# A change to a kernel

A Trainium2 kernel in raw Bass. Each change is traced through the code before it is run; then its result is given, and at the end why.

## The inputs

From the reference program:

~~~python
D_MODEL = 1024
BATCH = 1
SEQ = 256
DEPTH = 2
N_EVEN = (DEPTH + 1) // 2
N_ODD = DEPTH // 2
EPS = 1e-6
GDN_HEADS = D_MODEL // 256
GDN_DK = 128
GDN_DV = 128
GDN_CONV = 4
GDN_CHUNK = 64
SB_HEADS = D_MODEL // 128
SB_DH = 64
SB_BLOCK = 128
RET_HEADS = D_MODEL // 256
RET_DK = 256
RET_DV = 512
RET_CHUNK = 128
ROPE_BASE = 10000.0
FFN_HIDDEN = ((8 * D_MODEL // 3 + 255) // 256) * 256
GDN_QK = GDN_HEADS * GDN_DK
GDN_VW = GDN_HEADS * GDN_DV
SB_W = SB_HEADS * SB_DH
HYB_SPLITS = (GDN_QK, GDN_QK, GDN_VW, GDN_VW, GDN_HEADS, GDN_HEADS, SB_W, SB_W, SB_W)
HYB_IN = sum(HYB_SPLITS)
CONV_CH = 2 * GDN_QK + GDN_VW
MIX_W = GDN_VW + SB_W
RET_QK = RET_HEADS * RET_DK
RET_VW = RET_HEADS * RET_DV
RET_SPLITS = (RET_QK, RET_QK, RET_VW, RET_VW)
RET_IN = sum(RET_SPLITS)
MIX_WIDTH = D_MODEL
LRU_WIDTH = MIX_WIDTH // 2
LRU_BLOCKS = 8
LRU_BLOCK_DIM = LRU_WIDTH // LRU_BLOCKS
CONV_WIDTH = 4
LRU_C = 8.0
N_HEADS = 8
HEAD_DIM = (MIX_WIDTH - LRU_WIDTH) // N_HEADS
def setup_inputs(seed=0):
    out = dict(first_inputs(seed))
    for name, value in second_inputs(seed + 1).items():
        if name != "x":
            out[name + "_2"] = value
    return out
def setup_inputs(seed=0):
    import zlib
    import numpy as np
    out = dict(_drawn_inputs(seed))
    spreads = {}
    factors = {'sb_q_norm': 4.908,
     'sb_k_norm': 5.047,
     'lru_ba_2': 24.877,
     'lru_bx_2': 8.0,
     'cmp_pos_k_2': 33.556,
     'cmpk_b1_2': 50.342,
     'cmpk_b2_2': 64.0,
     'cmp_pos_v_2': 4.536,
     'cmpv_b1_2': 6.725,
     'cmpv_b2_2': 4.46,
     'gn_lru_g_2': 5.456,
     'gn_nsa_g_2': 5.116}
    for name, (base, spread) in spreads.items():
        noise = np.random.default_rng([zlib.crc32(name.encode()), seed]).standard_normal(out[name].shape)
        drawn = base * np.exp(spread * noise) if base else spread * noise
        out[name] = __import__('jax').numpy.asarray(drawn.astype(out[name].dtype))
    for name, factor in factors.items():
        out[name] = (out[name] * factor).astype(out[name].dtype)
    return out
~~~

## The kernel

This version passes the check below. Parts that the changes do not touch are left out, as marked.

~~~python
from contextlib import ExitStack
import numpy as np
import concourse.bass as bass
from concourse import mybir
F32 = mybir.dt.float32
F32R = mybir.dt.float32r
U32 = mybir.dt.uint32
ALU = mybir.AluOpType
AF = mybir.ActivationFunctionType
AX = mybir.AxisListType
P = 128
T = 256
# ... lines 13 to 16 left out
EPS = 1e-6
# ... lines 18 to 30 left out
    at = 0
# ... lines 32 to 50 left out
class Signal:
    def __init__(self, handle):
        self.handle, self.value, self.at, self.known = handle, 0, {}, False
    def up(self, name=None):
        self.value += 1
        if name is not None:
            self.mark(name)
        return self.handle, 1
    def mark(self, name):
        if self.known:
            assert self.at[name] == self.value, (name, self.at[name], self.value)
        self.at[name] = self.value
# ... lines 63 to 72 left out
    def then_inc(self, *a):
        return self
# ... lines 75 to 114 left out
class Room:
    def __init__(self, buf, spans):
        self.buf, self.spans = buf, [[a, b] for a, b in spans]
    def get(self, n, shape=None):
        for s in self.spans:
            if s[1] - s[0] >= n:
                v = self.buf[:, s[0]:s[0] + n]
                s[0] += n
                if shape:
                    names = "abcd"[:len(shape)]
                    v = v.rearrange(f"p ({' '.join(names)}) -> p {' '.join(names)}", **dict(zip(names, shape)))
                return v
        raise MemoryError(f"{n} words: {self.spans}")
    def mark(self):
        return [s[0] for s in self.spans]
# ... lines 130 to 132 left out
def bc(v, shape):
    return v.to_broadcast(list(shape))
# ... lines 135 to 138 left out
def program(nc, dr, out):
# ... lines 140 to 142 left out
    at = [nc.sbuf_base + (-nc.sbuf_base) % 32]
# ... lines 144 to 163 left out
    small_v = place("small", 144)
    o_keep = at[0]
    keepm, keepr = place("keep", 1024), place("keep_r", 1024, F32R, o_keep)
# ... lines 167 to 170 left out
    PS = ctx.enter_context(nc.psum_tensor("psum", [P, 8, 512], F32))
# ... lines 172 to 175 left out
    ident, ones, iota, tri = (cst0[:, quarter(i)] for i in range(4))
    cact, epsc = small_v[:, 132:140], small_v[:, 140:141]
    gmat = gmem.rearrange("p (t e) -> p t e", t=T)
    def bank(i, k=1):
        return PS[:, i, :] if k == 1 else PS[:, i:i + k, :]
    def top(i):
        return gmem[:, 32768 - 1024 * (i + 1):32768 - 1024 * i]
    def col(name, i=0, n=1):
        a = COL[name][0] + i
        return cols[:, a:a + n]
    def row(name, a=0, n=None):
# ... lines 187 to 197 left out
    ADDED = (7, 9)
    added = set()
# ... lines 200 to 255 left out
    X = Trio("main", sem)
    N = Trio("norm", sem)
    C = Trio("conv", sem)
    G = Trio("gdn", sem)
    K = Trio("stick", sem)
    A = Trio("ada", sem)
    R = Trio("ret", sem)
    S = Trio("nsa", sem)
    L = Trio("lru", sem)
    Q = Trio("route", sem)
    Z = Trio("spread", sem)
# ... lines 267 to 270 left out
    start_in, hyb_in, sh_in, rows_in = sem("start_in"), sem("hyb_in"), sem("sh_in"), sem("rows_in")
    col_in, x_in = sem("col_in"), sem("x_in")
    mod_in, nm1_in, ret_in = sem("mod_in"), sem("nm1_in"), sem("ret_in")
    cmp_in, lru_in, att_in, ln1_in, sub_in, ln2_in, xs_out = (
        [sem(f"{n}{l}") for l in range(2)] for n in ("cmp_in", "lru_in", "att_in", "ln1_in", "sub_in", "ln2_in", "xs_out"))
# ... lines 276 to 279 left out
    M = Room(gmem, [(0, 32768 - 4096)])
    con = M.get(11 * 128, (11, 128))
    maskneg, sbmask, negtri, negones = (con[:, i, :] for i in range(4))
    alog, dtb, gdnn, sbq, sbk = M.get(4), M.get(4), M.get(128), M.get(64), M.get(64)
# ... lines 284 to 286 left out
    qkv = [M.get(1024, (4, 256)) for _ in range(3)]
    gate = M.get(1024, (2, 512))
# ... lines 289 to 295 stand in the diff
    M.back(m1)
    sk_qT, sk_kT = M.get(1024, (4, 256)), M.get(1024, (4, 256))
    sk_aT = M.get(3072, (8, 384))
    sk_ta, sk_sp = (v.rearrange("p a n -> p (a n)")[:, 0:768].rearrange("p (h t) -> p h t", h=2) for v in sqkv[0:2])
# ... lines 300 to 312 left out
    M = Room(gmem, [(2 * FM * 256, 32768 - 10240)])
# ... lines 314 to 317 left out
    M = Room(gmem, [(0, 32768 - 10240)])
# ... lines 319 to 337 left out
    M = Room(gmem, [(0, 32768)])
    M.get(3200)
    btok, b2v = M.get(280), M.get(128)
    al = [alr[:, 0:1024].rearrange("p (h s) -> p h s", h=8), alr[:, 1024:3072].rearrange("p (h s) -> p h s", h=8)]
    ident_r = alr[:, 3072:3200]
    ccon = M.get(246)
# ... lines 344 to 350 stand in the diff
    gl, xc = M.get(1024, (4, 256)), M.get(1024, (4, 256))
    ra, ri, av = M.get(1024, (4, 256)), M.get(1024, (4, 256)), M.get(1024, (4, 256))
    a2 = lcb.rearrange("p m t -> p (m t)")[:, 0:1024].rearrange("p (m t) -> p m t", m=4)
# ... lines 354 to 360 stand in the diff
    cscm = M.get(512)
# ... lines 362 to 372 left out
    M = Room(gmem, [(16384, 32768)])
# ... lines 374 to 376 left out
    keep = keepm.rearrange("p (j t) -> p j t", j=4)
# ... lines 378 to 409 left out
    both = [v for i in range(68) for v in spread_[i:i + 1] + (pick + rest)[i:i + 1]]
# ... lines 411 to 418 left out
    def order(s):
# ... lines 420 to 433 left out
        for i in range(4):
            s["gate_rows"](i)
            bg.run(3)
            if i in (1, 2):
                s["gab_rows"](i - 1)
        bg.finish()
        bg.add(s["gdn"]())
        for i, (m, q) in enumerate(SECOND):
# ... lines 442 to 444 left out
        stick = s["stick"]()
        for c in range(3):
# ... lines 447 to 460 stand in the diff
        bg.finish()
# ... lines 462 to 585 left out
    def mod_dst(m):
        return mod_rows[m // 2][0][:, 512 * (m % 2):512 * (m % 2) + 512]
    def mod_bank(m):
        return FIRST.index((m, 0)) // 4 % 2 if m < 4 else m % 2
# ... lines 590 to 595 left out
    def tensor_program(pe):
        n_unit = [0]
        drained = {}
        def claim(*banks):
            for b in banks:
                if b in drained:
                    pe.wait_ge(*drained.pop(b))
        def mm(o, pairs, first=True, final=True, skip=False):
            for i, (a, b) in enumerate(pairs):
                ins = pe.matmul(o, a, b, start=first and i == 0, stop=final and i == len(pairs) - 1,
                                skip_group_check=skip)
            return ins
# ... lines 608 to 651 left out
        def out_last(b, c_of, ks, sig):
            pair = [(k, *next_unit()) for k in ks]
            for a in range(2):
                for k, j, hi, lo in pair:
                    for n in range(2):
                        e = slice(512 * n, 512 * n + 512)
# ... lines 658 to 662 left out
                    elif k == ks[1]:
# ... lines 664 to 672 left out
        def first_sums():
            pass
        def modulate(m, q):
            j = n_unit[0]
# ... lines 677 to 687 stand in the diff
            pe.wait_ge(raw_in[j % NRAW], 16 * (j // NRAW + 1))
            mm(bank(b), [(bc(cact[:, 2 * q + k:2 * q + k + 1], [P, P]), raws[j % NRAW][:, k * 512:(k + 1) * 512])
# ... lines 690 to 695 stand in the diff
            else:
                busy(3, 2)
# ... lines 698 to 726 left out
        def gate_rows(i):
# ... lines 728 to 732 left out
        def gab_rows(step):
# ... lines 734 to 744 left out
        def stick_rows(c, i):
# ... lines 746 to 748 left out
            for a in range(2):
                drained[a] = X.act["sqkv", c, a]
        def gdn():
# ... lines 752 to 874 left out
        def stick():
# ... lines 876 to 882 stand in the diff
                    drained[2 + a] = (K.dve, K.act)[a]["t", c, a]
# ... lines 884 to 886 left out
            for g0 in range(0, 8, 2):
                claim(2, 3)
                for j in range(2):
                    hh = g0 + j
                    r = slice(64 * (hh % 2), 64 * (hh % 2) + 64)
# ... lines 892 to 909 left out
            pe.wait_ge(*X.act["sqkv", 2, 1])
# ... lines 911 to 921 left out
        def hybrid_turn(g):
            pe.wait_ge(*(K.act["o", 1] if g else G.dve["done"]))
# ... lines 924 to 1041 left out
        def mix_col(l, i):
# ... lines 1043 to 1046 left out
            drained[b] = X.act["col", l, i]
# ... lines 1048 to 1053 left out
        def mix_conv(l, m):
            pass
        def cmp_hidden(l):
# ... lines 1057 to 1071 stand in the diff
            claim(4, 5, 6, 7)
            pe.wait_ge(lru_in[l], 16)
            pe.wait_ge(*L.dve["xc", l])
            for j in range(2):
# ... lines 1076 to 1081 left out
        def lru_step(l):
            pass
        def cmp_scores(l):
            claim(6)
            pe.wait_ge(*S.act["kc", l])
            pe.wait_ge(*X.act["col", l, 11])
# ... lines 1088 to 1255 left out
        def peer_v(l, e):
# ... lines 1257 to 1264 left out
            for a in range(2):
                for n in range(2):
                    v = slice(n * 512, (n + 1) * 512)
                    ins = mm3(bank(2 * a + n), [(ccr[:, c, 0, quarter(a)], ccr[:, c, 1, quarter(a)], hi[:, v], lo[:, v])],
                              e == 0, e == NEXP - 1, True)
            ins.then_inc(*W.pe.up(j))
        def peer_end(l):
# ... lines 1272 to 1278 stand in the diff
               "mix_start": mix_start, "mix_col": mix_col, "mix_rows": mix_rows, "mix_conv": mix_conv,
               "cmp_hidden": cmp_hidden, "cmp_out": cmp_out, "cmp_scores": cmp_scores, "cmp_turn": cmp_turn,
# ... lines 1281 to 1287 left out
    def scalar_program(act):
        ahead = Ahead()
        def f(o, a, func, **k):
            return act.activation(o, a, func, **k)
# ... lines 1292 to 1307 left out
        def done():
            return W.pe[ahead.unit]
# ... lines 1310 to 1312 left out
        def inverse_root(T_, name, v):
            act.wait_ge(*T_.dve[name, "var"])
            f(v, v, AF.Ln).then_inc(*T_.act.up())
            act.wait_ge(*T_.act.now)
            f(v, v, AF.Exp, scale=-0.5).then_inc(*T_.act.up((name, "root")))
# ... lines 1318 to 1328 left out
        def prologue():
            act.wait_ge(col_in, 16)
            f(cact, col("c", 0, 8), AF.Silu).then_inc(*X.act.up("cact"))
            split(0)
            softplus(L, "lam", lam8, lamt)
        def first_sums():
            act.wait_ge(x_in, 16)
            for a in range(2):
                f(hy_h[:, a, :], x[:, a, :], AF.Square,
                  accum_out=small_v[:, 2 + a:3 + a]).then_inc(*N.act.up(("hyb", "sq", a)))
# ... lines 1339 to 1343 left out
        def ada_norm(tag):
            h = norms[tag][0]
            ss = small_v[:, 0:2]
# ... lines 1347 to 1369 left out
        def gate_rows(i):
# ... lines 1371 to 1378 left out
        def gab_rows(step):
            pass
        def stick_rows(c, i):
# ... lines 1382 to 1386 left out
        def gdn():
# ... lines 1388 to 1391 left out
            for i in range(4):
                c, j = i // 2, i % 2
                act.wait_ge(*C.act["silu", c])
                f(gsq[i].rearrange("p h t -> p (h t)"), qkv[c][:, 2 * j:2 * j + 2, :].rearrange("p a t -> p (a t)"),
                  AF.Square).then_inc(*G.act.up(("sq", i)))
            yield
            nea = small_v[:, 32:36]
            act.wait_ge(hyb_in, 112)
            f(nea, alog, AF.Exp).then_inc(*G.act.up("nea"))
            softplus(G, "dt", g_, small_v[:, 0:32])
            for i in range(4):
                tmp = gsq[i].rearrange("p h t -> p (h t)")
                act.wait_ge(*G.pe["sq", i])
                f(tmp, bank(4 + i), AF.Ln, bias=epsc).then_inc(*G.act.up())
                act.wait_ge(*G.act.now)
                f(tmp, tmp, AF.Exp, scale=-0.5).then_inc(*G.act.up(("root", i)))
# ... lines 1408 to 1440 left out
            for a in range(2):
                act.wait_ge(*G.act["o", a])
                f(ET[a], oab[:, a, 0:512].rearrange("p (h e) -> p h e", h=4), AF.Square).then_inc(*G.act.up(("osq", a)))
            inverse_root(G, "o", small_v[:, 36:44])
            for a in range(2):
                yield
        def levels(a):
            for lv in range(7):
# ... lines 1449 to 1453 left out
                f(Xm[a], heads4(bank(4 + 2 * a)), AF.Copy).then_inc(*G.act.up(("Xm", a, lv)))
# ... lines 1455 to 1468 stand in the diff
                act.wait_ge(*K.pe["t", c, 1])
                f(dst[:, :, 128:256], bank(3).rearrange("p (k t) -> p k t", k=4), AF.Copy).then_inc(*K.act.up(("t", c, 1)))
            yield
            for g0 in range(0, 8, 2):
# ... lines 1473 to 1480 left out
                f(sk_ta, sk_ta, AF.Ln, bias=1.0).then_inc(*K.act.up(("ln", g0)))
# ... lines 1482 to 1485 left out
                f(sk_aT[:, g0:g0 + 2, :], sk_aT[:, g0:g0 + 2, :], AF.Exp).then_inc(*K.act.up(("a", g0)))
# ... lines 1487 to 1507 left out
        def ffn_in(l, m, i):
# ... lines 1509 to 1511 left out
            if i:
# ... lines 1513 to 1516 left out
                act.wait_ge(*done())
# ... lines 1518 to 1537 left out
        def ret_v(n, i):
            split()
            if i == 3:
                act.wait_ge(*done())
                for a in range(2):
                    f(rv[:, a, n * 512:(n + 1) * 512], bank(2 * (n % 2) + a), AF.Copy).then_inc(*X.act.up(("rv", n, a)))
        def ret_products():
            ss = small_v[:, 0:8]
            for hh in range(4):
                for a in range(2):
# ... lines 1548 to 1551 left out
                    f(rob[a][:, e], bank(b), AF.Square,
                      accum_out=ss[:, 4 * a + hh:4 * a + hh + 1]).then_inc(*R.act.up(("sq", hh, a)))
                    yield
        def ret_g(n, i):
            split()
            if i == 3:
                act.wait_ge(*done())
# ... lines 1559 to 1574 left out
        def mix_col(l, i):
# ... lines 1576 to 1580 left out
            act.wait_ge(*done())
            for j in range(i - 3 if i == 15 else i - 1, i + 1):
                c = MIX_COLS[j]
                src = bank(j // 2 % 2)[:, 256 * (j % 2):256 * (j % 2) + 256]
                bias = col(f"bin{l}", c)
                if c < 4:
                    f(lcb[:, c, 3:259], src, AF.Identity, bias=bias).then_inc(*X.act.up(("col", l, j)))
                elif c < 8:
                    f(gl[:, c - 4, :], src, AF.Gelu_apprx_tanh, bias=bias).then_inc(*X.act.up(("col", l, j)))
                elif c < 12:
                    f(nqT[:, c - 8, :], src, AF.Identity, bias=qb8[:, 4 * l + c - 8:4 * l + c - 7],
                      scale=0.125).then_inc(*X.act.up(("col", l, j)))
                else:
                    f(kv[:, c - 12, :], src, AF.Identity, bias=bias).then_inc(*X.act.up(("col", l, j)))
        def mix_rows(l, i):
            split()
# ... lines 1597 to 1611 stand in the diff
            for g in range(2):
                r = slice(64 * g, 64 * g + 64)
                f(kcT[r, g, :], bank(6)[r, 0:15], AF.Identity, bias=col(f"b2k{l}")[r]).then_inc(*S.act.up(("kc", l) if g else None))
        def lru_gates(l):
            f(my, x, AF.Copy, scale=ALPHA).then_inc(*X.act.up(("my", l)))
        def lru_decay(l):
            for j, (dst, bias) in enumerate(((ra, "ba"), (ri, "bx"))):
                act.wait_ge(*L.pe["r", l, j])
                for m in range(4):
                    f(dst[:, m, :], PS[:, 4 + 2 * j + m // 2, 256 * (m % 2):256 * (m % 2) + 256], AF.Sigmoid,
                      bias=col(f"{bias}{l}", m)).then_inc(*L.act.up(("r", l, j) if m == 3 else None))
            act.wait_ge(*X.dve["vtok", l, 1])
            f(gates, vtok[:, :, 256:280], AF.Sigmoid).then_inc(*S.act.up(("gates", l)))
        def lru_powers(l):
# ... lines 1626 to 1629 left out
            f(a2, av, AF.Square).then_inc(*L.act.up(("a2", l)))
# ... lines 1631 to 1635 left out
        def lru_y(l):
            act.wait_ge(*L.dve["y", l])
            f(xr[:, 0, 0:4, :], gl, AF.Copy).then_inc(*L.act.up(("hi", l)))
            f(ra, gl, AF.Square).then_inc(*L.act.up(("sq", l)))
# ... lines 1640 to 1724 left out
        def spread(l, a):
            act.wait_ge(*Q.dve["keep", l, a])
            for i in range(34):
                if i < 32:
# ... lines 1729 to 1733 left out
                    for j in range(4):
                        tk = 128 * a + 4 * i + j
                        f(ohaf[:, g, j, :], iota, AF.Square, bias=keep[:, 1, tk:tk + 1]).then_inc(*Z.act.up())
                    act.wait_ge(*Z.act.now)
                    f(oha[:, g, :, :], ohaf[:, g, :, :], AF.Relu, scale=-1.0,
                      bias=1.0).then_inc(*Z.act.up(("oh", l, a, i)))
# ... lines 1740 to 1753 left out
        def peer_u(l, e):
# ... lines 1755 to 1757 left out
            act.wait_ge(*done())
# ... lines 1759 to 1762 left out
            f(gel[e % NGEL], bank(e % 3)[:, 0:256], AF.Gelu_apprx_tanh).then_inc(*X.act.up(("gelu", l, e)))
# ... lines 1764 to 1776 left out
            if e == NEXP - 8:
                act.preload_act_table(AF.Sqrt)
# ... lines 1779 to 1785 stand in the diff
               "mix_start": mix_start, "mix_col": mix_col, "mix_rows": mix_rows, "mix_conv": mix_conv,
               "cmp_hidden": cmp_hidden, "cmp_out": cmp_out, "cmp_scores": cmp_scores, "cmp_turn": cmp_turn,
# ... lines 1788 to 1794 left out
    def vector_program(dve):
        ahead = Ahead()
        def ts(o, a, s1, s2, op0, op1=None):
            if op1 is None:
                return dve.tensor_scalar(o, a, s1, None, op0)
            return dve.tensor_scalar(o, a, s1, s2, op0, op1)
        def tt(o, a, b, op):
            return dve.tensor_tensor(o, a, b, op)
        def stt(o, a, s, b, op0, op1):
            return dve.scalar_tensor_tensor(out=o, in0=a, scalar=s, in1=b, op0=op0, op1=op1)
        def own(T_):
            dve.wait_ge(*T_.dve.now)
# ... lines 1807 to 1824 left out
        def done():
            return W.pe[ahead.unit]
# ... lines 1827 to 1831 left out
        def root(T_, name, v, scale, eps):
            own(T_)
            ts(v, v, scale, eps, ALU.mult, ALU.add).then_inc(*T_.dve.up((name, "var")))
            dve.wait_ge(*T_.act[name, "root"])
            dve.reciprocal(v, v).then_inc(*T_.dve.up((name, "rstd")))
        def inverse_root(T_, name, v, scale, eps):
            own(T_)
            ts(v, v, scale, eps, ALU.mult, ALU.add).then_inc(*T_.dve.up((name, "var")))
            dve.wait_ge(*T_.act[name, "root"])
        def newton(T_, name, y, v, t):
# ... lines 1842 to 1844 left out
            ts(y.bitcast(U32), t.bitcast(U32), -1.0, float(0x5f3759df), ALU.mult, ALU.add).then_inc(*T_.dve.up())
            for i in range(3):
# ... lines 1847 to 1849 left out
                stt(t, t, -0.5, v, ALU.mult, ALU.mult).then_inc(*T_.dve.up())
                own(T_)
                stt(y, t, 1.5, y, ALU.add, ALU.mult).then_inc(*T_.dve.up(name if i == 2 else None))
        def softplus(T_, name, v, tmp):
# ... lines 1854 to 1856 left out
            stt(a, v, -1.0, v, ALU.mult, ALU.max).then_inc(*T_.dve.up((name, "abs")))
            dve.wait_ge(*T_.act[name, "exp"])
            ts(w, a, 1.0, None, ALU.add).then_inc(*T_.dve.up((name, "w")))
            dve.wait_ge(*T_.act[name, "ln"])
            ts(w, w, -1.0, None, ALU.add).then_inc(*T_.dve.up())
            own(T_)
            ts(m, w, 0.0, None, ALU.is_equal).then_inc(*T_.dve.up())
# ... lines 1864 to 1874 left out
            stt(v, v, 0.0, q, ALU.max, ALU.add).then_inc(*T_.dve.up((name, "sp")))
# ... lines 1876 to 1880 left out
        def prologue():
            dve.wait_ge(start_in, 16)
            dve.wait_ge(col_in, 16)
            ts(epsc, ones[:, 0:1], EPS, None, ALU.mult).then_inc(*G.dve.up("epsc"))
# ... lines 1885 to 1887 left out
            for l in range(2):
                ts(lam8[:, 4 * l:4 * l + 4], col(f"lam{l}", 0, 4), -1.0, None, ALU.mult).then_inc(*L.dve.up())
                ts(qb8[:, 4 * l:4 * l + 4], col(f"bin{l}", 8, 4), 0.125, None, ALU.mult).then_inc(*L.dve.up())
            softplus(L, "lam", lam8, lamt)
            own(L)
            ts(lam8, lam8, -8.0, None, ALU.mult).then_inc(*L.dve.up("lam"))
        def first_sums():
            v, t, y = (small_v[:, i:i + 2] for i in (2, 4, 0))
            dve.wait_ge(*N.act["hyb", "sq", 1])
            ts(v, v, 1.0 / D, EPS, ALU.mult, ALU.add).then_inc(*N.dve.up())
            newton(N, ("hyb", "rstd"), y, v, t)
        def modulate(m, q):
# ... lines 1900 to 1902 left out
                split()
# ... lines 1904 to 1925 stand in the diff
                    stt(d, d, 1.0, hy_nm[:, 512 * (m - 2):512 * (m - 2) + 512], ALU.add,
                        ALU.mult).then_inc(*X.dve.up(("aa", m - 2)))
                    e = slice(512 * (m - 2), 512 * (m - 2) + 512)
                    own(X)
                    own(N)
                    for a in range(2):
                        stt(hy_h[:, a, e], x[:, a, e], small_v[:, a:a + 1], hy_aa[:, e], ALU.mult,
                            ALU.mult).then_inc(*N.dve.up())
                if m in (0, 1):
                    e = slice(512 * m, 512 * m + 512)
                    own(X)
                    own(N)
                    for a in range(2):
# ... lines 1939 to 1944 stand in the diff
        def ada_norm(tag):
            h, sh, aa = norms[tag]
            ss = small_v[:, 0:2]
# ... lines 1948 to 1957 left out
            for a in range(2):
                v = ss[:, a:a + 1]
                dve.wait_ge(*N.act[tag, "sq", a])
                ts(v, v, 1.0 / D, EPS, ALU.mult, ALU.add).then_inc(*N.dve.up((tag, "var", a)))
# ... lines 1962 to 1965 left out
                for g in range(2):
                    e = slice(512 * g, 512 * g + 512)
                    stt(h[:, a, e], h[:, a, e], v, sh[:, e], ALU.mult, ALU.add).then_inc(*N.dve.up((tag, "h", a, g)))
# ... lines 1969 to 1978 left out
        def conv(c):
            dve.wait_ge(*X.act["qkv", 2 * c + 1])
            own(C)
            for m in range(4):
                d = qkv[c][:, m, :]
                for j in range(4):
                    wc = col("hconv", j * 12 + c * 4 + m)
                    s = hy_cb[c][:, m, j:j + 256]
                    if j == 0:
                        ts(d, s, wc, None, ALU.mult).then_inc(*C.dve.up())
                    else:
                        own(C)
                        stt(d, s, wc, d, ALU.mult, ALU.add).then_inc(*C.dve.up(("cv", c) if m == j == 3 else None))
# ... lines 1992 to 1994 left out
        def gate_rows(i):
# ... lines 1996 to 1999 left out
        def gab_rows(step):
# ... lines 2001 to 2006 left out
        def stick_rows(c, i):
            split()
        def gdn():
# ... lines 2010 to 2019 left out
            for i in range(4):
                f = (128.0 ** -0.5, 1.0)[i // 2]
                tmp = gsq[i].rearrange("p h t -> p (h t)")
# ... lines 2023 to 2079 left out
            ss = small_v[:, 36:44]
            for a in range(2):
                dve.wait_ge(*G.act["osq", a])
                dve.tensor_reduce(ss[:, 4 * a:4 * a + 4], ET[a], AX.X, ALU.add).then_inc(*G.dve.up())
            inverse_root(G, "o", ss, 1.0 / 128, EPS)
            for a in range(2):
                o4 = oab[:, a, 0:512].rearrange("p (h e) -> p h e", h=4)
                own(G)
                tt(o4, o4, bc(ss[:, 4 * a:4 * a + 4].unsqueeze(2), [P, 4, 128]), ALU.mult).then_inc(*G.dve.up())
                own(G)
                tt(o4, o4, bc(gdnn.unsqueeze(1), [P, 4, 128]), ALU.mult).then_inc(*G.dve.up())
                own(G)
                tt(oab[:, a, 0:512], oab[:, a, 0:512], gate[:, a, :],
                   ALU.mult).then_inc(*G.dve.up("done" if a else None))
# ... lines 2094 to 2121 left out
                yield
        def stick():
# ... lines 2124 to 2143 stand in the diff
                dve.tensor_copy(dst[:, :, 0:128], bank(2).rearrange("p (k t) -> p k t", k=4)).then_inc(*K.dve.up(("t", c, 0)))
            yield
            mk = bc(sbmask.unsqueeze(1), [P, 2, 128])
            z = PS[:, 2:4, 0:384]
            for g0 in range(0, 8, 2):
                yield
                dve.wait_ge(*K.act["ln", g0])
                stt(sk_sp, z, 0.0, sk_ta, ALU.max, ALU.add).then_inc(*K.dve.up())
# ... lines 2152 to 2157 left out
                av_ = sk_aT[:, g0:g0 + 2, :]
                dve.wait_ge(*K.pe["later", g0])
                ts(av_, z, 0.0, None, ALU.min).then_inc(*K.dve.up(("min", g0)))
# ... lines 2161 to 2167 left out
        def hybrid_turn(g):
# ... lines 2169 to 2174 left out
            stt(top(2), top(2), 1.0, nf0, ALU.add, ALU.mult).then_inc(*X.dve.up())
        def residual(name, gt, tmp):
            ahead.step()
            for a in range(2):
                dve.wait_ge(*(done() if a else X.pe["half", name]))
                for n in range(2):
# ... lines 2181 to 2183 left out
                    tt(tmp[:, a, e], bank(b), gt[:, e], ALU.mult).then_inc(*X.dve.up())
                    own(X)
                    key = (name, i) if isinstance(name, str) else (*name, i)
                    tt(x[:, a, e], x[:, a, e], tmp[:, a, e], ALU.add).then_inc(*X.dve.up(key))
# ... lines 2188 to 2192 left out
        def mods(part):
            own_b, acc = bias_of[part], acc_of[part]
# ... lines 2195 to 2275 left out
        def ret_products():
            for hh in range(4):
                for a in range(2):
                    e = slice(512 * hh, 512 * hh + 512)
                    yield
                    dve.wait_ge(*R.act["sq", hh, a])
# ... lines 2282 to 2285 left out
        def ret_turn():
            ss = small_v[:, 0:8]
# ... lines 2288 to 2312 left out
        def mix_rows(l, i):
            split()
            if i == 2:
                dve.wait_ge(att_in[l], 48)
                dve.wait_ge(*done())
                for a in range(2):
                    tt(vtok[:, a, :], bank(2 + a)[:, 0:280], btok, ALU.add).then_inc(*X.dve.up(("vtok", l, a)))
        def mix_conv(l, m):
            d = xc[:, m, :]
            dve.wait_ge(*X.act["col", l, 2 + m])
            dve.wait_ge(*zeroed[l, "pad"])
            for j in range(4):
                s, wc = lcb[:, m, j:j + 256], col(f"conv{l}", j * 4 + m)
                if j == 0:
                    ts(d, s, wc, col(f"convb{l}", m), ALU.mult, ALU.add).then_inc(*L.dve.up())
                else:
                    own(L)
                    stt(d, s, wc, d, ALU.mult, ALU.add).then_inc(*L.dve.up(("xc", l) if m == j == 3 else None))
        def cmp_hidden(l):
            pass
        def cmp_out(l):
            dve.wait_ge(cmp_in[l], 64)
            dve.wait_ge(*S.pe["kv", l])
            dve.wait_ge(*S.act["kc", l])
            tt(vct, bank(6)[:, 128:256], b2v, ALU.add).then_inc(*S.dve.up(("vc", l)))
            own(S)
            tt(vcb, bc(vct.rearrange("p (g e) -> p g e", g=2).unsqueeze(2), [P, 2, 4, 64]),
               bc(rmask.unsqueeze(1).unsqueeze(3), [P, 2, 4, 64]), ALU.mult).then_inc(*S.dve.up(("vcb", l)))
        def lru_gates(l):
            pass
        def lru_decay(l):
            dve.wait_ge(*L.act["r", l, 0])
            tt(ra, ra, bc(lam8[:, 4 * l:4 * l + 4].unsqueeze(2), [P, 4, 256]), ALU.mult).then_inc(*L.dve.up(("ra", l)))
# ... lines 2346 to 2349 left out
        def lru_input(l):
            dve.wait_ge(*L.act["a2", l])
            stt(ra, a2, 1.0, ra, ALU.add, ALU.mult).then_inc(*L.dve.up(("u2", l)))
# ... lines 2353 to 2360 left out
        def lru_y(l):
            dve.wait_ge(*X.act["col", l, 15])
# ... lines 2363 to 2367 left out
        def lru_norm(l):
            dve.wait_ge(*L.pe["ss", l])
            ts(rt[:, 0:2], bank(5)[:, 0:2], 1.0 / 512, LN_EPS, ALU.mult, ALU.add).then_inc(*L.dve.up(("ss", l)))
            newton(L, ("rms", l), rn[:, 0:2], rt[:, 0:2], rt[:, 2:4])
        def cmp_scores(l):
# ... lines 2373 to 2382 left out
            dve.tensor_reduce(mx, e, AX.X, ALU.max).then_inc(*S.dve.up())
            own(S)
            tt(e, e, bc(mx.unsqueeze(3), [P, 2, 8, 15]), ALU.subtract).then_inc(*S.dve.up(("d", l)))
        def cmp_weights(l):
# ... lines 2387 to 2389 left out
            dve.tensor_reduce(sm_, e, AX.X, ALU.add).then_inc(*S.dve.up())
# ... lines 2391 to 2396 left out
            tt(inv, inv, bc(cmpv.unsqueeze(2), [P, 2, 8]), ALU.mult).then_inc(*S.dve.up())
            own(S)
            tt(e, e, bc(inv.unsqueeze(3), [P, 2, 8, 15]), ALU.mult).then_inc(*S.dve.up(("p", l)))
# ... lines 2400 to 2419 left out
        def att_values(l, st):
# ... lines 2421 to 2425 left out
            tmp = nscr.rearrange("p (h e) -> p h e", h=8)
# ... lines 2427 to 2531 left out
        def router(l, a):
# ... lines 2533 to 2593 left out
            ts(slot[:, 1, :], slot[:, 1, :], -1.0, None, ALU.mult).then_inc(*Q.dve.up(("slot", l, a)))
# ... lines 2595 to 2651 left out
                halve(l, e + 1)
                split()
# ... lines 2654 to 2660 stand in the diff
               "mix_start": mix_start, "mix_col": mix_col, "mix_rows": mix_rows, "mix_conv": mix_conv,
               "cmp_hidden": cmp_hidden, "cmp_out": cmp_out, "cmp_scores": cmp_scores, "cmp_turn": cmp_turn,
# ... lines 2663 to 2669 left out
    def sync_program(sp):
        n_load = [0]
        def load():
            j = n_load[0]
            n_load[0] += 1
            if j >= NU:
                return
            if j >= NRAW:
                k = j - NRAW
                sp.wait_ge(*(X.dve["used", k] if k in added else (W.pe if k in plain else W.dve)[k]))
            src, n = units[j]
            sp.dma_start(raws[j % NRAW][:, 0:n], src).then_inc(raw_in[j % NRAW], 16)
# ... lines 2682 to 2707 left out
    def pool_program(pool):
        def load(dst, src, s):
            pool.dma_start(dst, src).then_inc(s, 16)
# ... lines 2711 to 2725 left out
        def aux(part):
            load(top(5 if part == 0 else 8), row("nm1" if part == 0 else "nf1"), nm1_in)
            for n in MOD_PARTS[part]:
                if n - MOD_PARTS[part][0] >= 2:
                    pool.wait_ge(*A.dve["bias", n - 2])
# ... lines 2731 to 2734 left out
                load(bias_of[part][0:1, n % 2, :], dr["rows"][o:o + 512].unsqueeze(0), bias_in[n % 2])
                for q in range(4):
# ... lines 2737 to 2739 left out
                    load(aux_of[part][:, u % NAUX, :], dr["ada_w"][of, m, q], aux_in[u % NAUX])
# ... lines 2741 to 2746 left out
        load(rcon, dr["cst"][:, o:o + 1536], ret_in)
        aux(1)
        for l in range(2):
            if l == 0:
# ... lines 2751 to 2758 stand in the diff
            pool.memset(kin, 0.0).then_inc(*zeroed.up((l, "kin")))
            pool.memset(lcb[:, :, 0:3], 0.0).then_inc(*zeroed.up())
            pool.memset(cscm, 0.0).then_inc(*zeroed.up((l, "pad")))
            pool.memset(kcT, 0.0).then_inc(*zeroed.up((l, "kc")))
            pool.memset(hvm, 0.0).then_inc(*zeroed.up((l, "hv")))
            load(wab, dr["lru_w"][l].rearrange("m p n -> p m n"), lru_in[l])
            pool.wait_ge(*X.act["col", l, 1])
            pool.wait_ge(*zeroed[l, "hv"])
            for i, (src, pos) in enumerate(((0, "posk"), (3, "posv"))):
                for g in range(2):
                    r = slice(64 * g, 64 * g + 64)
                    k4 = kv[r, src, :].rearrange("p (c l) -> p l c", l=16)
                    for half in range(2):
                        pb = bc(col(f"{pos}{l}", 16 * half, 16)[r].unsqueeze(2), [64, 16, 15])
                        if i + g + half:
                            pool.wait_ge(*kin_made.now)
                        pool.tensor_tensor(kin[r, i, 16 * half:16 * half + 16, 15 * g:15 * g + 15],
                                           k4[:, :, half:half + 15], pb,
                                           ALU.add).then_inc(*kin_made.up(l if i + g + half == 3 else None))
            load(alr[:, 0:3072], const("alibi0", 3072), att_in[l])
            load(ident_r, const("ident"), att_in[l])
            load(btok, row(f"btok{l}"), att_in[l])
# ... lines 2781 to 2830 left out
        same = (i[:, None] // (2 * s)) == (i[None, :] // (2 * s))
# ... lines 2832 to 2867 left out
def arrays_of(inp):
# ... lines 2869 to 2887 left out
    pr("sbq", inp["sb_q_norm"])
    pr("sbk", inp["sb_k_norm"])
    q = 1024 + np.arange(512).reshape(2, 4, 64).transpose(1, 0, 2).reshape(-1)
    kc, vc, ks, vs, kw, vw = (1536 + 128 * i + np.arange(128) for i in range(6))
    order = np.concatenate([np.arange(1024), q, kc, ks, kw, vc, vs, vw, 2304 + np.arange(24)])
# ... lines 2893 to 2900 stand in the diff
        pc(f"conv{l}", by_col(inp["conv_w_2"][l].reshape(-1)))
        pc(f"convb{l}", by_col(inp["conv_b_2"][l]))
# ... lines 2903 to 2907 left out
        for j, n in enumerate("kv"):
            pc(f"pos{n}{l}", np.concatenate([inp[f"cmp_pos_{n}_2"][l].T] * 2, 0))
            pc(f"b1{n}{l}", np.concatenate([inp[f"cmp{n}_b1_2"][l]] * 2)[:, None])
# ... lines 2911 to 2918 stand in the diff
            for m in range(4):
                for g in range(2):
                    e = slice(64 * g, 64 * g + 64)
# ... lines 2922 to 2926 left out
    uv = np.empty((2, NEXP, P, 2, 1024), np.float32)
# ... lines 2928 to 2951 left out
def kernel(**inputs):
# ... lines 2953 to 2955 left out
    arrays, dr = {}, {}
    for name, a in arrays_of({k: np.asarray(v) for k, v in inputs.items()}).items():
        arrays[f"in_{name}"] = np.ascontiguousarray(a)
        dr[name] = nc.dram_tensor(f"in_{name}", a.shape, F32, kind="ExternalInput").ap()
# ... lines 2960 to 2963 left out
~~~

## The check

Each version is built for the chip and then run in the instruction-level simulator with its race detector on. The run must end, and the outputs must be finite and agree with the reference within bounds. A version can fail by a data race, a semaphore race, a deadlock, NaN or inf, wrong values, a read of memory that it has not written, or a refusal by the build. The simulator fills memory that was never written with NaN and refuses most reads of bytes that still belong to an earlier tile.

## Change 1, to the kernel above

~~~diff
--- before.py
+++ after.py
@@ -289,7 +289,7 @@
     sqkv = [M.get(1024, (2, 512)) for _ in range(3)]
     gab = M.get(16, (2, 8))
     gabT = M.get(256)[0:8]
-    ada_acc = keepm[:, 0:512]
+    ada_acc = {m: keepm[:, 512 * i:512 * i + 512] for i, m in enumerate(ADDED)}
     m1 = M.mark()
     hy_sh, hy_aa, hy_nm = M.get(D), M.get(D), M.get(D)
     hy_cb = [M.get(4 * 259, (4, 259)) for _ in range(3)]
@@ -344,7 +344,7 @@
     cmpb = ccon[:, 0:240].rearrange("p (a h c) -> p a h c", a=2, h=8)
     cmpv, rmask = ccon[:, 240:242], ccon[:, 242:246]
     wab = M.get(1024, (8, 128))
-    w1, w2 = M.get(4096, (2, 32, 64)), M.get(512, (2, 2, 128))
+    w1, w2 = M.get(4096, (32, 128)), M.get(256, (2, 128))
     nqT, kv = M.get(1024, (4, 256)), M.get(1024, (4, 256))
     vtok = M.get(560, (2, 280))
     lcb = M.get(4 * 259, (4, 259))
@@ -354,7 +354,7 @@
     kin = M.get(1920, (2, 32, 30))
     hk = M.get(30)[0:64].rearrange("p (g c) -> p g c", g=2)
     hvm = M.get(256)
-    hv4 = hvm[0:64].rearrange("p (g r c) -> p g r c", g=2, r=4)
+    hv4 = hvm[64:128].rearrange("p (g r c) -> p g r c", g=2, r=4)
     kcT, vct = M.get(30, (2, 15)), M.get(128)
     vcb = M.get(512, (2, 4, 64))
     onsa = M.get(1024, (2, 512))
@@ -447,14 +447,19 @@
             for i in range(4):
                 s["stick_rows"](c, i)
                 bg.run(3)
+            if c == 0:
+                s["stick_q"]()
             if c == 1:
                 bg.add(stick)
         for i, (m, q) in enumerate(THIRD):
             s["modulate"](m, q)
             if i % 2:
                 bg.run(6)
+            if i == 11:
+                s["add_up"](ADDED[0])
         bg.until_done(stick)
         s["hybrid_turn"](1)
+        s["add_up"](ADDED[1])
         for k in HYB_OUT[0:4]:
             s["hybrid_out"](k)
             bg.run(4)
@@ -677,11 +682,6 @@
             n_unit[0] += 1
             b = mod_bank(m)
             if m in ADDED:
-                if q == 3:
-                    claim(b)
-                    pe.wait_ge(*X.dve["used", j])
-                    mm(bank(b), [(ones, ada_acc)]).then_inc(*X.pe.up(("added", m)))
-                    drained[b] = X.dve["mod", m]
                 return
             if q == 0:
                 claim(b)
@@ -690,6 +690,14 @@
                          for k in range(2)], q == 0, q == 3, True).then_inc(*W.pe.up(j))
             if q == 3:
                 drained[b] = X.dve["mod", m]
+        def add_up(m):
+            b = mod_bank(m)
+            claim(b)
+            pe.wait_ge(*X.dve["acc", m])
+            mm(bank(b), [(ones, ada_acc[m])]).then_inc(*X.pe.up(("added", m)))
+            drained[b] = X.dve["mod", m]
+        def stick_q():
+            pass
         def first_norm(g):
             if g == 0:
                 pe.wait_ge(start_in, 16)
@@ -876,7 +884,7 @@
             sq, sk, sv_ = sqkv
             yield
             for c, src in enumerate((sq, sk)):
-                pe.wait_ge(*K.dve["qk"])
+                pe.wait_ge(*K.dve["qk"[c]])
                 for a in range(2):
                     claim(2 + a)
                     turn4(2 + a, src[:, a, :], 0, K.pe.up(("t", c, a)))
@@ -1057,15 +1065,14 @@
             claim(7)
             pe.wait_ge(cmp_in[l], 64)
             pe.wait_ge(*kin_made[l])
-            for i in range(2):
-                mm(bank(7)[0:64, 32 * i:32 * i + 30],
-                   [(w1[:, i, q, :], kin[:, i, q, :]) for q in range(32)]).then_inc(*S.pe.up(("h", l, i)))
+            mm(bank(7)[:, 0:60].rearrange("p (i n) -> p i n", i=2),
+               [(w1[:, q, :], kin[:, :, q, :]) for q in range(32)]).then_inc(*S.pe.up(("h", l)))
             drained[7] = S.act["h", l, 1]
         def cmp_out(l):
             claim(6)
             pe.wait_ge(*S.act["h", l, 1])
-            mm(bank(6)[:, 0:15], [(w2[0:64, 0, g, :], hk[:, g, :]) for g in range(2)])
-            mm(bank(6)[:, 128:256], [(hv4[:, g].rearrange("p r c -> p (r c)"), w2[0:64, 1, g, :])
+            mm(bank(6)[:, 0:15], [(w2[0:64, g, :], hk[:, g, :]) for g in range(2)])
+            mm(bank(6)[:, 128:256], [(hv4[:, g].rearrange("p r c -> p (r c)"), w2[64:128, g, :])
                                      for g in range(2)]).then_inc(*S.pe.up(("kv", l)))
             drained[6] = S.dve["vc", l]
         def lru_gates(l):
@@ -1272,7 +1279,7 @@
             for i in range(4):
                 drained[i] = X.dve["y", l, i]
         order({"prologue": prologue, "first_sums": first_sums, "first_norm": first_norm, "modulate": modulate, "ada_norm": ada_norm, "qkv": qkv_, "conv": conv,
-               "gate_rows": gate_rows, "gab_rows": gab_rows, "stick_rows": stick_rows, "gdn": gdn, "stick": stick,
+               "gate_rows": gate_rows, "gab_rows": gab_rows, "stick_rows": stick_rows, "gdn": gdn, "stick_q": stick_q, "stick": stick, "add_up": add_up,
                "hybrid_turn": hybrid_turn, "hybrid_out": hybrid_out, "mods": mods, "ffn_in": ffn_in,
                "ffn_out": ffn_out_, "ret_qk": ret_qk, "ret_scores": ret_scores, "ret_v": ret_v,
                "ret_products": ret_products, "ret_g": ret_g, "ret_turn": ret_turn, "ret_out": ret_out_,
@@ -1455,14 +1462,18 @@
                 yield
                 yield
                 yield
+        def stick_q():
+            tmp = sk_aT.rearrange("p h t -> p (h t)")[:, 0:1024].rearrange("p (a n) -> p a n", a=2)
+            act.wait_ge(*X.act["sqkv", 0, 1])
+            f(tmp, sqkv[0], AF.Square).then_inc(*K.act.up(("sq", 0)))
+        def add_up(m):
+            pass
         def stick():
             sq, sk, _ = sqkv
             tmp = sk_aT.rearrange("p h t -> p (h t)")[:, 0:1024].rearrange("p (a n) -> p a n", a=2)
-            for c in range(2):
-                act.wait_ge(*X.act["sqkv", c, 1])
-                if c:
-                    act.wait_ge(*K.dve["ss", 0])
-                f(tmp, sqkv[c], AF.Square).then_inc(*K.act.up(("sq", c)))
+            act.wait_ge(*X.act["sqkv", 1, 1])
+            act.wait_ge(*K.dve["ss", 0])
+            f(tmp, sqkv[1], AF.Square).then_inc(*K.act.up(("sq", 1)))
             inverse_root(K, "rs", small_v[:, 44:76])
             yield
             for c, dst in enumerate((sk_qT, sk_kT)):
@@ -1597,15 +1608,16 @@
         def mix_conv(l, m):
             pass
         def cmp_hidden(l):
-            act.wait_ge(*S.pe["h", l, 1])
+            act.wait_ge(*S.pe["h", l])
             for i in range(2):
-                h = bank(7)[0:64, 32 * i:32 * i + 30].rearrange("p (g c) -> p g c", g=2)
+                r = slice(64 * i, 64 * i + 64)
+                h = bank(7)[r, 30 * i:30 * i + 30].rearrange("p (g c) -> p g c", g=2)
                 if i == 0:
-                    f(hk, h, AF.Gelu_apprx_tanh, bias=col(f"b1k{l}")[0:64]).then_inc(*S.act.up(("h", l, 0)))
+                    f(hk, h, AF.Gelu_apprx_tanh, bias=col(f"b1k{l}")[r]).then_inc(*S.act.up(("h", l, 0)))
                 else:
                     act.wait_ge(*zeroed[l, "hv"])
                     f(hv4[:, :, :, 0:15], bc(h.unsqueeze(2), [64, 2, 4, 15]), AF.Gelu_apprx_tanh,
-                      bias=col(f"b1v{l}")[0:64]).then_inc(*S.act.up(("h", l, 1)))
+                      bias=col(f"b1v{l}")[r]).then_inc(*S.act.up(("h", l, 1)))
         def cmp_out(l):
             act.wait_ge(*S.pe["kv", l])
             act.wait_ge(*zeroed[l, "kc"])
@@ -1779,7 +1791,7 @@
         def peer_end(l):
             pass
         order({"prologue": prologue, "first_sums": first_sums, "first_norm": first_norm, "modulate": modulate, "ada_norm": ada_norm, "qkv": qkv_, "conv": conv,
-               "gate_rows": gate_rows, "gab_rows": gab_rows, "stick_rows": stick_rows, "gdn": gdn, "stick": stick,
+               "gate_rows": gate_rows, "gab_rows": gab_rows, "stick_rows": stick_rows, "gdn": gdn, "stick_q": stick_q, "stick": stick, "add_up": add_up,
                "hybrid_turn": hybrid_turn, "hybrid_out": hybrid_out, "mods": mods, "ffn_in": ffn_in,
                "ffn_out": ffn_out_, "ret_qk": ret_qk, "ret_scores": ret_scores, "ret_v": ret_v,
                "ret_products": ret_products, "ret_g": ret_g, "ret_turn": ret_turn, "ret_out": ret_out_,
@@ -1904,22 +1916,23 @@
             if m in ADDED:
                 j = ahead.unit
                 dve.wait_ge(raw_in[j % NRAW], 16 * (j // NRAW + 1))
-                if m == ADDED[1] and q == 0:
-                    dve.wait_ge(*X.pe["added", ADDED[0]])
+                acc = ada_acc[m]
                 for k in range(2):
                     r, c = raws[j % NRAW][:, k * 512:(k + 1) * 512], cact[:, 2 * q + k:2 * q + k + 1]
                     if q + k == 0:
-                        ts(ada_acc, r, c, None, ALU.mult).then_inc(*X.dve.up())
+                        ts(acc, r, c, None, ALU.mult).then_inc(*X.dve.up())
                     else:
                         own(X)
-                        stt(ada_acc, r, c, ada_acc, ALU.mult, ALU.add).then_inc(*X.dve.up(("used", j) if k else None))
-            if q == 3:
+                        stt(acc, r, c, acc, ALU.mult, ALU.add).then_inc(*X.dve.up(("used", j) if k else None))
+                if q == 3:
+                    X.dve.mark(("acc", m))
+            elif q == 3:
                 d = mod_dst(m)
                 if m == 2:
                     dve.wait_ge(sh_in, 48)
                 if m == 4:
                     dve.wait_ge(mod_in, 48)
-                dve.wait_ge(*(X.pe["added", m] if m in ADDED else done()))
+                dve.wait_ge(*done())
                 tt(d, d, bank(mod_bank(m)), ALU.add).then_inc(*X.dve.up(("mod", m)))
                 if m in (2, 3):
                     own(X)
@@ -1939,6 +1952,17 @@
                         tt(hy_h[:, a, e], hy_h[:, a, e], hy_sh[:, e], ALU.add).then_inc(*N.dve.up(("hyb", "h", a, m)))
                 if m == 1:
                     split(0)
+        def add_up(m):
+            d = mod_dst(m)
+            dve.wait_ge(*X.pe["added", m])
+            tt(d, d, bank(mod_bank(m)), ALU.add).then_inc(*X.dve.up(("mod", m)))
+        def stick_q():
+            tmp = sk_aT.rearrange("p h t -> p (h t)")[:, 0:1024]
+            dve.wait_ge(hyb_in, 112)
+            stt(sbq, sbq, 0.125, sbk, ALU.mult, ALU.mult).then_inc(*K.dve.up())
+            dve.wait_ge(*K.act["sq", 0])
+            dve.tensor_reduce(small_v[:, 44:60], tmp.rearrange("p (h e) -> p h e", e=64), AX.X,
+                              ALU.add).then_inc(*K.dve.up(("ss", 0)))
         def first_norm(g):
             for a in range(2):
                 lo_of("hyb", xr, a, g, 4 + 2 * a + g)
@@ -2124,20 +2148,18 @@
             sq, sk, _ = sqkv
             tmp = sk_aT.rearrange("p h t -> p (h t)")[:, 0:1024].rearrange("p (a n) -> p a n", a=2)
             ss = small_v[:, 44:76]
+            dve.wait_ge(*K.act["sq", 1])
+            dve.tensor_reduce(ss[:, 16:32], tmp.rearrange("p a (h e) -> p (a h) e", e=64), AX.X,
+                              ALU.add).then_inc(*K.dve.up(("ss", 1)))
+            inverse_root(K, "rs", ss, 1.0 / 64, EPS)
+            own(K)
             for c in range(2):
-                dve.wait_ge(*K.act["sq", c])
-                dve.tensor_reduce(ss[:, 16 * c:16 * c + 16], tmp.rearrange("p a (h e) -> p (a h) e", e=64), AX.X,
-                                  ALU.add).then_inc(*K.dve.up(("ss", c)))
-            inverse_root(K, "rs", ss, 1.0 / 64, EPS)
-            for c, g in ((0, sbq), (1, sbk)):
                 v = sqkv[c].rearrange("p a (h e) -> p (a h) e", e=64)
-                own(K)
-                tt(v, v, bc(ss[:, 16 * c:16 * c + 16].unsqueeze(2), [P, 16, 64]), ALU.mult).then_inc(*K.dve.up())
-                own(K)
-                tt(v, v, bc(g.unsqueeze(1), [P, 16, 64]), ALU.mult).then_inc(*K.dve.up())
-            sqv = sq.rearrange("p a n -> p (a n)")
-            own(K)
-            ts(sqv, sqv, 0.125, None, ALU.mult).then_inc(*K.dve.up("qk"))
+                tt(v, v, bc(ss[:, 16 * c:16 * c + 16].unsqueeze(2), [P, 16, 64]),
+                   ALU.mult).then_inc(*K.dve.up("k" if c else None))
+                if c == 0:
+                    own(K)
+                    tt(v, v, bc(sbq.unsqueeze(1), [P, 16, 64]), ALU.mult).then_inc(*K.dve.up("q"))
             yield
             for c, dst in enumerate((sk_qT, sk_kT)):
                 dve.wait_ge(*K.pe["t", c, 0])
@@ -2654,7 +2676,7 @@
         def peer_end(l):
             pass
         order({"prologue": prologue, "first_sums": first_sums, "first_norm": first_norm, "modulate": modulate, "ada_norm": ada_norm, "qkv": qkv_, "conv": conv,
-               "gate_rows": gate_rows, "gab_rows": gab_rows, "stick_rows": stick_rows, "gdn": gdn, "stick": stick,
+               "gate_rows": gate_rows, "gab_rows": gab_rows, "stick_rows": stick_rows, "gdn": gdn, "stick_q": stick_q, "stick": stick, "add_up": add_up,
                "hybrid_turn": hybrid_turn, "hybrid_out": hybrid_out, "mods": mods, "ffn_in": ffn_in,
                "ffn_out": ffn_out_, "ret_qk": ret_qk, "ret_scores": ret_scores, "ret_v": ret_v,
                "ret_products": ret_products, "ret_g": ret_g, "ret_turn": ret_turn, "ret_out": ret_out_,
@@ -2751,8 +2773,8 @@
                 pool.wait_ge(*X.dve["ffn out", 1, 3])
             else:
                 pool.wait_ge(*N.dve[("l2", 0), "x", 1])
-            load(w1, dr["cmp_w1"][l].rearrange("i p l n -> p i l n"), cmp_in[l])
-            load(w2[0:64], dr["cmp_w2"][l].rearrange("m p g n -> p m g n"), cmp_in[l])
+            load(w1, dr["cmp_w1"][l].rearrange("p l i n -> p l (i n)"), cmp_in[l])
+            load(w2, dr["cmp_w2"][l], cmp_in[l])
             load(b2v, row(f"b2v{l}"), cmp_in[l])
             o = CST["cmpb"][0]
             load(ccon, dr["cst"][:, o:o + 246], cmp_in[l])
@@ -2893,8 +2915,8 @@
     w_in2 = np.ascontiguousarray(inp["w_in_2"][:, :, order])
     b_in2 = inp["b_in_2"][:, order]
     lru_w = np.zeros((2, 8, P, P), np.float32)
-    cmp_w1 = np.zeros((2, 2, P, 32, 64), np.float32)
-    cmp_w2 = np.zeros((2, 2, 64, 2, P), np.float32)
+    cmp_w1 = np.zeros((2, P, 32, 2, 64), np.float32)
+    cmp_w2 = np.zeros((2, P, 2, P), np.float32)
     for l in range(2):
         pc(f"bin{l}", by_col(b_in2[l, 0:2048]))
         pr(f"btok{l}", b_in2[l, 2048:])
@@ -2911,8 +2933,8 @@
             w1 = inp[f"cmp{n}_w1_2"][l].reshape(32, 64, 64).transpose(1, 0, 2)
             for g in range(2):
                 e = slice(64 * g, 64 * g + 64)
-                cmp_w1[l, j, e] = w1
-                cmp_w2[l, j, :, g, e] = inp[f"cmp{n}_w2_2"][l]
+                cmp_w1[l, e, :, j] = w1
+                cmp_w2[l, 64 * j:64 * j + 64, g, e] = inp[f"cmp{n}_w2_2"][l]
         pc(f"b2k{l}", np.concatenate([inp["cmpk_b2_2"][l]] * 2)[:, None])
         pr(f"b2v{l}", np.concatenate([inp["cmpv_b2_2"][l]] * 2))
         for j, n in enumerate(("lru_wa_2", "lru_wx_2")):
~~~

### Trace

1. Hunks in order.
 - `ada_acc` becomes two 512-word halves of `keepm`, keyed 7 and 9.
 - `w1` is `(32, 128)`; `w2` shrinks from 512 to 256 words.
 - `hv4` moves to partitions 64 to 127.
 - `order` gains `stick_q` after c == 0, `add_up(7)` at i == 11 and `add_up(9)` after `hybrid_turn(1)`.
 - PE: the ADDED matmul moves into `add_up`; the stick wait splits into "q" and "k"; `cmp_hidden` becomes one 60-column group in bank 7; `cmp_out` uses `w2[64:128]`.
 - ACT: the q Square moves into `stick_q`; `cmp_hidden` reads partition halves.
 - DVE: per-m accumulators, `add_up`, `stick_q`, reshaped norms.
 - Pool loads and host packing follow the new layouts. Three `order` dictionaries gain the names.

2. Accumulators. `keepm` is `place("keep", 1024)`, so 0:512 and 512:1024 fit. Removed wait: DVE's `X.pe["added", ADDED[0]]`, which guarded reuse of the single accumulator by m = 9. With separate halves no such reuse remains. For q = 0, k = 0 `ts` writes; the next seven steps `own(X)` then `stt`. At q = 3, k = 1 the `up(("used", j))` raises the count and `X.dve.mark(("acc", m))` names that same count. PE's `wait_ge(*X.dve["acc", m])` therefore covers the last write. Does another early user hold words 512:1024? The printed user is `keep`, for the router much later; other lines are left out.

3. `add_up` banks. `mod_bank(7)` and `mod_bank(9)` are both 1. `claim(1)` waits for whatever drained it; then `drained[1] = X.dve["mod", m]`, so the second call waits for the first DVE drain. DVE waits `X.pe["added", m]` before reading bank 1. `THIRD` is left out, so whether i == 11 falls inside an open group in bank 1 cannot be read. In m order a 4-unit group ends at each i ≡ 3 mod 4, and 11 is such an index; eight to twelve units in, m = 7 could be complete.

4. Does `hybrid_turn` consume the scale row before m = 9 is added? DVE's body ends in `stt(top(2), top(2), 1.0, nf0, ...)`, and `add_up(9)` comes after `hybrid_turn(1)`. If that `stt` ran for g = 1 and `top(2)` were m 8 and 9's row, the values would be wrong and the tt would follow without `own(X)`. Lines 2169 to 2174 and 462 on are left out. PE's `hybrid_turn` waits `G.dve["done"]` for g = 0, and `bg.run(4)` still runs after `hybrid_turn(1)`, followed by `bg.finish()`. So gdn finishes later and g = 0 naturally is the later turn. The `stt` may happen once only, and the printed structure fits it being with g = 0. No printed line shows a failure.

5. Modulate's DVE branch. For ADDED the `elif q == 3` is skipped, so d is untouched until `add_up`. The `mod_in` wait is at m == 4, a non-ADDED m earlier on the same queue, so the row is loaded. Sync's reuse wait `X.dve["used", k]` still has its mark. PE's dropped wait on "used" is replaced by "acc", the same count.

6. `stick_q`, its scratch. After `M.back(m1)`: `sk_qT` 0 to 1024, `sk_kT` to 2048, `sk_aT` from 2048. The first 1024 of `sk_aT` are words 2048 to 3072 from m1, which is exactly `hy_nm`; `hy_cb` starts at 3072 and is untouched. Is `hy_nm` still live? Its read is `stt(d, d, 1.0, hy_nm...)` for m 2 and 3, followed by `own(X)` before `hy_h` is written. The row matmuls consume the normed `hy_h`, and ACT waits `X.act["sqkv", 0, 1]`, produced from them. The order is transitive through semaphores.

7. `stick_q`, its order. ACT's Square ups `("sq", 0)`; DVE waits it, reduces into `small_v[:, 44:60]` and ups `("ss", 0)`. ACT's later Square into the same tmp waits `K.dve["ss", 0]`. `sbq` is rewritten after `hyb_in` 112. `stick` is added only after c == 1, so it is emitted later on every engine and the K counts stay in order. ACT reaches `stick_q` without needing DVE's `stick_q`, so no cycle.

8. Norm arithmetic. Old: q·rs·sbq·0.125 against k·rs·sbk. New: q·rs·(0.125·sbq·sbk) against k·rs. Only the dot product per column uses both, so scores agree. `inverse_root` begins with `own(K)`, covering `sbq`, ss 0 and ss 1, and ends after the root. c = 0: tt, `own`, tt marks "q". c = 1: tt marks "k", on another buffer. `"qk"[c]` gives "q" then "k", both marked; PE transposes each after its wait. ACT's read of `sqkv[1]` ends before `("sq", 1)`.

9. `cmp_hidden`. Weights `w1[:, q, :]` are 128 by 128, moving `kin[:, :, q, :]` is 2 by 30, output 60 columns in one bank. Column block j of `cmp_w1[l, e, :, j]` gives output rows 64j. Useful blocks: rows 0:64, columns 0:30, and rows 64:128, columns 30:60. ACT reads exactly `bank(7)[r, 30 * i:30 * i + 30]`. `pc(f"b1{n}{l}")` holds the bias twice, so `[64:128]` is right. ACT's `S.pe["h", l]` matches the new mark; bank 7 drains on `("h", l, 1)`.

10. `cmp_out`. `hv4` is 64 partitions by 2·4·32; `hvm` is zeroed whole, waited through `zeroed[l, "hv"]`. `w2[64:128, g, :]` and `hv4` both start at partition 64, matching j = 1 in `cmp_w2`. `cmp_in` still counts four loads, 64. `hk` pairs with `w2[0:64]`.

11. Does bank 6 collide? The first group uses row tile 0 to 63, the second row tile 64 to 127, with no wait between. The Trainium skill's PSUM page says different row tiles may not write one bank at once, and that two such writes into one bank × quadrant raise the collision. This is a real chip hazard that the old code, with both at rows 0:64, lacked. Both are TensorE writes to disjoint columns, and matmuls start and finish in program order, so no bytes are shared. Whether the check's race detector models row-tile concurrency within one engine is not shown. It remains a suspicion, not a certain failure.

12. Space. The room shrinks by 256 words, so later buffers shift down. Pool's loads still wait `X.dve["ffn out", 1, 3]` or the `l2` signal before writing. Cross-room overlaps at 16384 lie in left-out lines.

13. Weighing. No printed line yields a certain fault. The riskiest new access is the bank 6 write from row tile 64 behind row tile 0 (a PSUM conflict if modelled), then `add_up(9)` against the scale row. Same-queue matmul order and disjoint columns answer the first as far as bytes go; the `G.dve["done"]` turn order speaks for the second. The forecast is a pass, with a bank conflict as the leading alternative.

Verdict before the run: it passes the check (chance of passing: 71 in 100).

### Result

The version failed with a data race.

~~~text
PsumBankConflict: PSUM bank conflict (core 0): PE WRITE(psum) and the earlier PE WRITE(psum) both use PSUM bank 6, partitions 0-31, and nothing orders them: the earlier instruction is PE instruction #4270 and engine PE is only synchronized with PE instructions through #4244. PSUM collision: two Tensor Engine matmuls from different row tiles (stationary operands at SBUF partitions 0 and 64, tiling mode 64x128) write the same PSUM bank quadrant (partitions 0-127 and 0-127) without ordering. The PE array runs different row tiles of one tiling mode concurrently; on trn2 this is NRT error 1004 (PSUM_COLLISION) at 4 or more fp32 columns per matmul and silently wrong sums at 1-2 columns.
Prior Instruction I-21709 :  PE Matmult out=[dt.float32@psum_set+3072:[[4096, 128], [1, 15]]] in=[dt.float32@gmem_49_set+19929:[[32768, 64], [1, 15]], dt.float32@gmem_49_set+9102:[[32768, 64], [1, 128]]] start_tensor_calc=False stop_tensor_calc=True tile_size=(64, 128) tile_position=(0, 0) 
Current Instruction I-21710 :  PE Matmult out=[dt.float32@psum_set+3200:[[4096, 128], [1, 128]]] in=[dt.float32@gmem_49_set+2106126:[[32768, 64], [1, 128]], dt.float32@gmem_49_set+2117096:[[32768, 64], [1, 128]]] start_tensor_calc=True stop_tensor_calc=False tile_size=(64, 128) tile_position=(64, 0) 
~~~

## Trying a fix

Step 11 found this fault. I-21710, at tile_position=(64, 0), is the `hv4` group; PE #4270 (I-21709), at (0, 0), ends the `hk` group. Both write bank 6, with PE synchronized only through #4244. A PE completion wait between the groups keeps the `w2` packing.

~~~diff
--- before.py
+++ after.py
@@ -1072,5 +1072,6 @@
             claim(6)
             pe.wait_ge(*S.act["h", l, 1])
-            mm(bank(6)[:, 0:15], [(w2[0:64, g, :], hk[:, g, :]) for g in range(2)])
+            mm(bank(6)[:, 0:15], [(w2[0:64, g, :], hk[:, g, :]) for g in range(2)]).then_inc(*S.pe.up())
+            pe.wait_ge(*S.pe.now)
             mm(bank(6)[:, 128:256], [(hv4[:, g].rearrange("p r c -> p (r c)"), w2[64:128, g, :])
                                      for g in range(2)]).then_inc(*S.pe.up(("kv", l)))
~~~

The wait holds the row tile 64 group until the last row tile 0 matmul has completed, in both layers. The new increment precedes `("kv", l)`, whose mark moves up with it, and follows ACT's wait on `("h", l)`, so no wait is satisfied early. `now` on `S.pe` is likely the same property as `T_.dve.now`. The main risk left is a hidden fault in later layout or values, since the run stopped in `cmp_out`. Chance of passing: 86 in 100.

The patched version passed the check.

The patched version passed the check; it was not run on a chip. The pass bears out the wait on `S.pe.now` and that `S.pe` has `now`, which the forecast guessed from left-out lines. The patch cures the fault: the `hv4` group starts after the `hk` group has completed. It gives up only the overlap of those two groups and keeps the whole change.

## Why change 1 failed

The deciding rule is on the Trainium skill's PSUM page: different row tiles may not write one PSUM bank at the same time, and software has to order them. Before the change both groups of `cmp_out` had their operands at rows 0:64, one row tile, so queue order was enough. A chip would be harmed too: the groups write 15 and 128 columns, both above the 4 from which the page gives error 1004 for such a collision.

The trace in hindsight. Step 11 found the exact pair and the right rule, then dismissed it. It wrote that "matmuls start and finish in program order, so no bytes are shared" and left the conflict as "a suspicion, not a certain failure".

Matmuls do start and finish in program order, but that does not keep two row tiles from running at the same time. Disjoint columns do not help either, since the page cited in that step has a collision go by bank × quadrant, not by address. The operands at `w2[0:64, ...]` and `w2[64:128, ...]`, both outputs in `bank(6)` over all partitions, and no `wait_ge` between the two `mm` calls settled the case from the printed code.

Step 13 wrote that "No printed line yields a certain fault", which is false. It ranked the hazard first, yet let "same-queue matmul order and disjoint columns" answer it. It should have forecast a failure. The patched version adds just the missing order.

To carry over. When a change moves a matmul's operands to another start partition (0 to 64 here), check which other matmuls write the same PSUM bank and quadrant from a different row tile. In one tiling mode, queue order and disjoint columns do not separate them; another bank, another quadrant of the bank, or a wait for the earlier matmuls to complete does.
